# A change to a kernel

A Trainium2 kernel in raw Bass. Each change is traced through the code before it is run; then its result is given, and at the end why.

## The inputs

From the reference program:

~~~python
D_MODEL = 2048
BATCH = 1
SEQ = 512
DEPTH = 1
D_MIX = D_MODEL
WIDTH_A = D_MIX // 2
WIDTH_B = D_MIX - WIDTH_A
CHUNK = 128
HEADS_A = 8
DH_A = WIDTH_A // HEADS_A
HEADS_B = 16
DH_B = WIDTH_B // HEADS_B
Q_BLOCK = 128
EPS = 1e-6
SPLIT_SIZES = (WIDTH_A, WIDTH_A, WIDTH_A, WIDTH_B, WIDTH_B, WIDTH_B, WIDTH_B, HEADS_B)
D_IN = sum(SPLIT_SIZES)
DEPTH_2 = 2
GRID_W = 64
CTX_LEN = 256
GLA_HEADS = 4
GLA_DK = 256
GLA_DV = 256
GLA_KEY_W = GLA_HEADS * GLA_DK
GLA_VAL_W = GLA_HEADS * GLA_DV
GLA_GATE_RANK = 16
GLA_TAU = 16.0
GLA_CHUNK = 64
CONV_W = D_MODEL // 2
CONV_K = 3
POOL_W = D_MODEL
POOL_WINDOWS = (2, 4, 8, 16)
POOL_GROUP = POOL_W // len(POOL_WINDOWS)
E_SIZES = (GLA_KEY_W, GLA_VAL_W, GLA_GATE_RANK, GLA_GATE_RANK, GLA_KEY_W, GLA_VAL_W,
           CONV_W, CONV_W, CONV_W, CONV_W)
E_IN = sum(E_SIZES)
E_STATE_COLS = GLA_KEY_W + GLA_VAL_W + 2 * GLA_GATE_RANK
E_MIX = GLA_VAL_W + CONV_W
O_IN = 2 * POOL_W
LN_EPS = 1e-5
_drawn_inputs = setup_inputs
def setup_inputs(seed=0):
    out = dict(first_inputs(seed))
    for name, value in second_inputs(seed + 1).items():
        if name != "x":
            out[name + "_2"] = value
    return out
def setup_inputs(seed=0):
    import zlib
    import numpy as np
    out = dict(_drawn_inputs(seed))
    spreads = {}
    factors = {'b_ada': 4.917,
     'ln_v_b': 8.0,
     'ctx_2': 8.0,
     'c_ctx_2': 8.0,
     'b_ada_2': 6.424,
     'w_gate_f_2': 8.0,
     'b_gate_f_2': 8.0,
     'w_gate_b_2': 8.0,
     'b_gate_b_2': 8.0,
     'gla_norm_w_2': 47.913,
     'pool_scale_2': 46.305}
    for name, (base, spread) in spreads.items():
        noise = np.random.default_rng([zlib.crc32(name.encode()), seed]).standard_normal(out[name].shape)
        drawn = base * np.exp(spread * noise) if base else spread * noise
        out[name] = jnp.asarray(drawn.astype(out[name].dtype))
    for name, factor in factors.items():
        out[name] = (out[name] * factor).astype(out[name].dtype)
    return out
~~~

## The kernel

This version passes the check below. Parts that the changes do not touch are left out, as marked.

~~~python
import numpy as np
import concourse.bass as bass
from concourse import mybir
P = 128
D = 2048
S = 512
SC = 256
KT = D // P
GC = 512
NT = S // P
NTC = SC // P
EPS, LN_EPS = 1e-6, 1e-5
ALPHA = float(np.float32(4.0 ** 0.25))
# ... lines 14 to 16 left out
GRID_R, GRID_W = 8, 64
# ... lines 18 to 22 left out
def plan():
    g = []
    def add(name, w, col, n, mode, operand, kt=KT, tile0=0, tok=S, width=GC):
# ... lines 26 to 53 left out
    first = {}
    kc = 0
    for n, x in enumerate(g):
        x["kc"] = kc
        kc += x["kt"] if x["name"] != "va" else 0
        first.setdefault(x["name"], n)
# ... lines 60 to 66 stand in the diff
    return g, first, total
GROUPS, FIRST, CHUNKS = plan()
DVE_EVAC = ("wo1", "wo2", "wo3", "xp", "pool")
N_START = 8
VEC = {}
# ... lines 72 to 74 left out
    VEC[_n] = _at
# ... lines 76 to 82 left out
assert KT in [T_HEAD + sum(T_LEVEL[:n + 1]) for n in range(len(LEVELS))]
def first_use(operand):
    return next(n for n, x in enumerate(GROUPS) if x["operand"] == operand)
# ... lines 86 to 88 left out
def split_behind(n, t):
    g = GROUPS[n]
    if g["name"] == "gb" and g["i"] == 1 and t < 12:
        return [(1, t)]
    if g["name"] == "egb" and g["i"] == 1 and (t < 4 or t >= 8):
        return [(4, t)]
    if g["name"] == "gt" and g["i"] == 3:
        return [(6, t)]
    if g["name"] == "pool" and g["i"]:
        return [(7, 4 * (g["i"] - 1) + t)]
    return []
# ... lines 100 to 103 left out
def early(n):
    if n and GROUPS[n - 1]["operand"] == GROUPS[n]["operand"] or GROUPS[n]["name"] in ("cr", "pool"):
        return 0
    if GROUPS[n]["operand"] in LAST_TILES:
        return LAST_STEPS
    return min(GROUPS[n]["kt"], KT - 4)
# ... lines 110 to 114 left out
TMP = 0
AT_X_TOK, AT_START, AT_WS_RAW = 0, 8192, 16384
AT_RSTD_X, AT_PARK = 6144, 6656
# ... lines 118 to 124 stand in the diff
    2048, 2560, 3072, 7168, 8192, 9216, 10240, 11264, 13312, 15360, 15872)
AT_CONV, CONV_SLOTS = 3072, 7
AT_ROWS, AT_GATE = 2048, 4352
AT_OUT = 8704
ARENA = 17408
class Build:
    def __init__(self, nc, A, out):
        self.nc, self.A, self.out = nc, A, out
        f32, f32r, u8 = mybir.dt.float32, mybir.dt.float32r, mybir.dt.uint8
        def sb(name, shape, dt=f32):
            return nc.alloc_sbuf_tensor(name, shape, dt)
        self.op_hi = sb("op_hi", [P, KT, S], f32r)
        self.op_lo = sb("op_lo", [P, KT, S], f32r)
        self.Y = sb("Y", [P, KT, S])
# ... lines 139 to 141 left out
        self.a_raw = sb("a_raw", [P, 2, 2, GC])
        self.acc = sb("acc", [P, 2, 2, GC])
        self.const = sb("const", [P, N_CONST])
        self.masks = sb("masks", [P, len(LEVELS), P], u8)
        self.vec = sb("vec", [P, NVEC])
# ... lines 147 to 152 stand in the diff
        self.ident, self.ones = c[:, 0:P], c[:, P:2 * P]
        self.tri_gt, self.tri_lt = c[:, 2 * P:3 * P], c[:, 3 * P:4 * P]
        self.causal, self.eye2 = c[:, 4 * P:5 * P], c[:, 5 * P:6 * P]
# ... lines 156 to 162 left out
        self.bank_free = [self.sem("even_banks_free"), self.sem("odd_banks_free")]
# ... lines 164 to 167 left out
    def at(self, word, *shape):
        n = 1
        for k in shape:
            n *= k
        assert word + n <= ARENA, (word, shape)
        v = self.arena[:, word:word + n]
        if len(shape) == 2:
            v = v.rearrange("p (a b) -> p a b", a=shape[0])
        if len(shape) == 3:
            v = v.rearrange("p (a b c) -> p a b c", a=shape[0], b=shape[1])
        return v
    def sem(self, name):
        if name not in self.sems:
            self.sems[name] = self.nc.alloc_semaphore(name)
        return self.sems[name]
# ... lines 183 to 201 left out
def sync_program(B, sp):
    A, sem, at = B.A, B.sem, B.at
# ... lines 204 to 231 left out
        sp.wait_ge(sem("scaled"), 4 * m)
        sp.dma_start(B.x_sp, B.Y[:, :, :]).then_inc(sem("spilled"), 16)
    def weights(n, m, r=0):
# ... lines 235 to 240 left out
        first = k_tile(g, 2 * m) - g["tile0"]
# ... lines 242 to 258 left out
        before = n and GROUPS[n - 1]["part"] is not None
# ... lines 260 to 285 left out
        sp.dma_start(at(AT_XRES, 4, S), B.x_sp[:, 4 * i:4 * i + 4, :]).then_inc(sem("residual_in"), 16)
# ... lines 287 to 316 left out
    def head_turn(i):
        g = GROUPS[FIRST["beside"]]
        for m in range(KT):
# ... lines 320 to 322 left out
            cols = slice(col, col + GC) if isinstance(i, int) else bass.ds(i * 2 * GC + col, GC)
# ... lines 324 to 355 left out
    for n, name in enumerate(names):
# ... lines 357 to 376 left out
        if name == "f":
            sp.wait_ge(sem("op_tile"), KT)
            sp.wait_ge(sem("va_used"), 4 * SLABS)
            for r, v in enumerate(("ln_v_g", "ln_v_b")):
                sp.dma_start(at(TMP, 2, 1024)[:, r, :], A[v].to_broadcast([P, 1024])).then_inc(sem("ln_rows_in"), 16)
# ... lines 382 to 388 left out
        if name in ("wo1", "wo2", "wo3"):
            residual(n)
        if name == "wo1" and g["i"] == 3:
            sp.dma_start(at(AT_CTOK, NTC, D), A["ctx_2"][0].rearrange("(n p) d -> p n d", p=P)).then_inc(sem("ctx_in"), 16)
# ... lines 393 to 403 stand in the diff
        sp.dma_start(dst[32:33, d, :], B.A[b][0:1, cols]).then_inc(signal, 16)
N_ROW_LOADS = 12
LAG = 3
def pool_program(B, pool):
    nc, sem, at = B.nc, B.sem, B.at
# ... lines 409 to 417 left out
    pool.wait_ge(B.bank_free[n % 2], n // 2 + 1)
# ... lines 419 to 430 left out
    A, sem = B.A, B.sem
# ... lines 432 to 458 left out
def scalar_program(B, act):
    nc, sem, at, ps, Y = B.nc, B.sem, B.at, B.ps, B.Y
    ACT = mybir.ActivationFunctionType
    f32 = mybir.dt.float32
    Act = nc.scalar.activation
    def high_tile(c, width):
# ... lines 465 to 467 left out
        if c >= RING:
            act.wait_ge(sem("w_used"), c - RING + 1)
        Act(B.w_hi[:, c % RING, 0:width], B.w_raw[:, raw, c % 2, 0:width], ACT.Copy).then_inc(sem("hi_done"), 1)
    def step(n, t):
        c, k, width = GROUPS[n]["kc"], GROUPS[n]["kt"], GROUPS[n]["width"]
        after = GROUPS[n + 1]["width"] if n + 1 < len(GROUPS) else 0
        if t < k - 4:
            high_tile(c + 4 + t, width)
        elif after:
            high_tile(c + 4 + t, after)
# ... lines 478 to 484 stand in the diff
                    if t % 2 == 0:
                        act.wait_ge(B.w_in[raw], r * 16 + 16 * (t // (2 * RAW) + 1))
                    act.wait_ge(sem("w_used"), r * 8 + (t - RING + 1))
                    Act(B.w_hi[:, t % RING, 0:width], B.w_raw[:, raw, t % 2, 0:width],
                        ACT.Copy).then_inc(sem("hi_done"), 1)
        else:
# ... lines 491 to 496 stand in the diff
            if g["name"] == "gb" and t in (0, 8):
                act.wait_ge(sem("tmp_free"), tmp_uses(n) + t // 8)
            if g["name"] == "egb" and t == 0:
                act.wait_ge(sem("tmp_free"), tmp_uses(n) + 1)
            if g["name"] == "egb" and k >= 8:
# ... lines 502 to 504 left out
            if g["name"] == "pool" and t == 0:
                act.wait_ge(B.bank_free[(n - 1) % 2], (n - 1) // 2 + 1)
            high_operand(k)
    def high_operand(k):
        Act(B.op_hi[:, k, :], Y[:, k, :], ACT.Copy).then_inc(sem("op_high"), 1)
# ... lines 510 to 517 left out
            high_tile(GROUPS[n]["kc"] + 4 + t, GC)
# ... lines 519 to 524 left out
    def split_hi(operand, src, tok=S, tiles=KT, ready=None):
        if operand:
            last = max(x["kc"] + x["kt"] for x in GROUPS if x["operand"] == operand - 1)
            act.wait_ge(sem("w_used"), last)
        for t in range(tiles):
            Act(B.op_hi[:, t, 0:tok], src(t), ACT.Copy).then_inc(sem("op_high"), 1)
            if 4 <= t < 4 + early(first_use(operand)):
# ... lines 532 to 548 stand in the diff
                act.wait_ge(sem("x_turned"), 4 * j + 4)
            k = 4 * m + j
            if j >= 2:
                act.wait_ge(sem("squares_summed"), k - 1)
            Act(sqr[:, j % 2, :], Y[:, 4 * j:4 * j + 4, :].rearrange("p a b -> p (a b)"),
                ACT.Square).then_inc(sem("squared"), 1)
        act.wait_ge(sem("variance"), m + 1)
        r = at(AT_RSTD if m else AT_RSTD_X, 1, S)[:, 0, :]
# ... lines 557 to 574 stand in the diff
    Act(B.vec[:, :], ps[:, 0, 0:NVEC], ACT.Copy)
    nc.scalar.drain()
    Act(B.vec[:, 0:48], B.vec[:, 0:48], ACT.Silu).then_inc(sem("vec_ready"), 1)
# ... lines 578 to 584 stand in the diff
            act.wait_ge(sem("modulated"), k + 1)
            Act(B.op_hi[:, k, :], slab_input(B, slab)[:, t, :], ACT.Copy).then_inc(sem("op_high"), 1)
    for c in range(4):
        high_tile(c, GROUPS[FIRST["f"]]["width"])
    for n, g in enumerate(GROUPS):
# ... lines 590 to 606 left out
                act.wait_ge(sem("parked"), SLABS)
# ... lines 608 to 613 left out
        bank = 4 * (n % 2)
        free = B.bank_free[n % 2]
        if name not in DVE_EVAC:
            act.wait_ge(sem("w_used"), g["kc"] + g["kt"])
# ... lines 618 to 655 left out
        if name == "ck":
            Act(at(AT_KC, NTC, 1024)[:, :, i * GC:(i + 1) * GC], ps[:, bank:bank + 2, :], ACT.Copy).then_inc(free, 1)
        if name == "cv":
            Act(at(AT_VC, NTC, 1024)[:, :, i * GC:(i + 1) * GC], ps[:, bank:bank + 2, :], ACT.Copy).then_inc(free, 1)
# ... lines 660 to 662 left out
        if name == "r":
            act.wait_ge(sem("gates_cleared"), 2)
            Act(B.arena[0:32, AT_RT:AT_RT + S], ps[0:32, bank, :], ACT.Copy).then_inc(free, 1)
        if name == "ek":
            Act(Y[:, 4 * i:4 * i + 4, :], banks, ACT.Copy).then_inc(free, 1)
        if name == "eq":
            Act(Y[:, 8 + 4 * i:12 + 4 * i, :], banks, ACT.Copy, scale=DK ** -0.5).then_inc(free, 1)
        if name == "ev":
            Act(at(AT_VE, NT, 1024)[:, :, i * GC:(i + 1) * GC], banks, ACT.Copy).then_inc(free, 1)
        if name == "gt":
            Act(at(AT_GATE, KT, S)[:, 4 * i:4 * i + 4, :], banks, ACT.Silu).then_inc(free, 1)
# ... lines 674 to 696 stand in the diff
    nc, sem, at, ps, Y = B.nc, B.sem, B.at, B.ps, B.Y
    ACT = mybir.ActivationFunctionType
    Act = nc.scalar.activation
    logit, p_t = at(AT_LOGIT, 2, S), at(AT_PT, 2, S)
    kc = GROUPS[attention_first(k)]["kc"]
# ... lines 702 to 712 left out
                act.wait_ge(sem("w_used"), i * 16 + (c - RING + 1))
# ... lines 714 to 734 left out
        act.wait_ge(sem("w_used"), i * 16 + (kc + KT))
# ... lines 736 to 748 left out
    nc, sem, at, ps = B.nc, B.sem, B.at, B.ps
    ACT = mybir.ActivationFunctionType
    Act = nc.scalar.activation
# ... lines 752 to 755 left out
    Act(tc, tc, ACT.Exp, scale=-1.0)
    nc.scalar.drain()
    Act(tc, tc, ACT.Ln, bias=1.0).then_inc(sem("ctx_log"), 1)
# ... lines 759 to 765 left out
def gla_scalar(B, act):
    nc, sem, at, ps, Y = B.nc, B.sem, B.at, B.ps, B.Y
    ACT = mybir.ActivationFunctionType
    Act = nc.scalar.activation
# ... lines 770 to 772 left out
    first = FIRST["beside"]
    kc = GROUPS[first]["kc"]
# ... lines 775 to 786 left out
                act.wait_ge(sem("w_used"), i * 32 + (c - RING + 1))
# ... lines 788 to 790 left out
            act.wait_ge(sem("w_used"), i * 32 + (kc + KT * (k + 1)))
# ... lines 792 to 804 left out
        Act(tmp, tmp, ACT.Exp, scale=-1.0)
        high_to(6)
        nc.scalar.drain()
        Act(tmp, tmp, ACT.Ln, bias=1.0).then_inc(sem("g_log"), 1)
# ... lines 809 to 841 left out
        Act(at(AT_R, 1, S), at(AT_R, 1, S), ACT.Exp, scale=-0.5).then_inc(sem("o_deviation"), 1)
# ... lines 843 to 845 left out
def tensor_program(B, pe):
    nc, sem, at, ps, Y = B.nc, B.sem, B.at, B.ps, B.Y
    f32 = mybir.dt.float32
    mm = nc.tensor.matmul
    def turn(out, src, rows=P):
        return nc.tensor.transpose(out, src, B.ident[0:rows, 0:rows])
# ... lines 852 to 857 left out
    def tile_products(g, n, slot, t, taken=None, left=None):
        bank = 4 * (n % 2)
        k = k_tile(g, t)
        first, last_t = t == 0, t == g["kt"] - 1
        hi, lo = B.w_hi[:, slot, :], B.w_lo[:, slot, :]
        if g["mode"] == "T":
            w, tok = g["width"], g["tok"]
            for j in range((w + P - 1) // P):
# ... lines 866 to 871 stand in the diff
                cols = slice(j * P, j * P + m)
                mm(dst, hi[:, cols], B.op_hi[:, k, 0:tok], start=first, stop=False)
                mm(dst, hi[:, cols], B.op_lo[:, k, 0:tok], start=False, stop=False)
                last = mm(dst, lo[:, cols], B.op_hi[:, k, 0:tok], start=False, stop=last_t)
# ... lines 876 to 885 left out
    def group(n, r=None):
        g = GROUPS[n]
        c = lambda v, per: v if r is None else r * per + v
        if n >= 2:
            pe.wait_ge(B.bank_free[n % 2], c(n // 2, 1))
        pending = n >= 2 and GROUPS[n - 2]["part"] is not None
        taken = c(ordinal(n - 1), 2) if pending else None
        hook = n >= 1 and GROUPS[n - 1]["part"] is not None
        for t in range(g["kt"]):
# ... lines 895 to 915 stand in the diff
            pe.wait_ge(sem("squared"), 4 * m + j + 1)
            for t in range(4):
                last = mm(ps[:, 7, :], B.ones, sqr[:, j % 2, t, :], start=j + t == 0, stop=j + t == 6)
            last.then_inc(sem("squares_summed"), 1)
# ... lines 920 to 924 left out
        last = turn(ps[:, 0, r * P:r * P + k], rows[0:k, r, :], k)
# ... lines 926 to 936 left out
        last = turn(ps[:, 5 + h // 4, h % 4 * P:(h % 4 + 1) * P], at(AT_WS_RAW, HEADS_A, P)[:, h, :])
# ... lines 938 to 942 left out
            pe.wait_ge(sem("parked"), slab)
        else:
            pe.wait_ge(sem("variance"), 1)
# ... lines 946 to 1005 left out
    run(F["ev"], 1)
    gla_tensor(B, pe, tile_products)
# ... lines 1008 to 1015 stand in the diff
    run(F["gt"] + 2, 1)
# ... lines 1017 to 1032 stand in the diff
    mm = nc.tensor.matmul
    for n in (FIRST["v"], FIRST["v"] + 1):
        pe.wait_ge(B.bank_free[n % 2], n // 2 + 1)
    o = ordinal(FIRST["v"] + 2)
# ... lines 1037 to 1052 left out
def attention_tensor(B, pe, k, tile_products):
    nc, sem, at, ps = B.nc, B.sem, B.at, B.ps
    mm = nc.tensor.matmul
# ... lines 1056 to 1058 left out
    with pe.Fori(0, 2) as i:
# ... lines 1060 to 1063 left out
            tile_products(g, 0, (g["kc"] + t) % RING, t, left=left if t == 0 else None).then_inc(sem("w_used"), 1)
# ... lines 1065 to 1070 left out
        for s in range(18):
            if s < 16:
                pair, half, b = s // 8, s // 4 % 2, s % 4
# ... lines 1074 to 1102 left out
def context_tensor(B, pe):
    nc, sem, at, ps = B.nc, B.sem, B.at, B.ps
    mm = nc.tensor.matmul
# ... lines 1106 to 1109 left out
    pe.wait_ge(sem("normed"), 4)
# ... lines 1111 to 1119 left out
    for d in range(2):
        for t in range(NTC):
            for c in range(2):
                bank = 4 * d + 2 * t + c
# ... lines 1124 to 1138 left out
def gla_tensor(B, pe, tile_products):
    nc, sem, at, ps = B.nc, B.sem, B.at, B.ps
    mm = nc.tensor.matmul
# ... lines 1142 to 1148 left out
    kc = GROUPS[FIRST["beside"]]["kc"]
    with pe.Fori(0, GLA_HEADS) as i:
# ... lines 1151 to 1159 left out
                tile_products(g, 0, (kc + used) % RING, t, left=left if t == 0 else None).then_inc(sem("w_used"), 1)
# ... lines 1161 to 1211 left out
        for a in range(2):
            cols = slice(a * P, (a + 1) * P)
# ... lines 1214 to 1226 left out
def vector_program(B, dve):
    nc, sem, at, ps, Y = B.nc, B.sem, B.at, B.ps, B.Y
    ALU, AX = mybir.AluOpType, mybir.AxisListType
    f32 = mybir.dt.float32
    V = nc.vector
# ... lines 1232 to 1234 left out
            dve.wait_ge(sem("w_used"), c - RING + 1)
        V.tensor_tensor(B.w_lo[:, c % RING, 0:width], B.w_raw[:, c // 2 % RAW, c % 2, 0:width],
                        B.w_hi[:, c % RING, 0:width].bitcast(f32), ALU.subtract).then_inc(sem("lo_done"), 1)
    def part_tile(n, t):
# ... lines 1239 to 1249 left out
        for v, first in enumerate(vectors):
            col = B.vec[:, first + t:first + t + 1]
            sums = B.acc[:, o % 2, v, :]
# ... lines 1253 to 1257 left out
    def step(n, t):
        g = GROUPS[n]
        after = GROUPS[n + 1]["width"] if n + 1 < len(GROUPS) else 0
        if t < g["kt"] - 4:
            low_tile(g["kc"] + 4 + t, g["width"])
        elif after:
            low_tile(g["kc"] + 4 + t, after)
        if g["part"] is not None and g["name"] != "f":
            part_tile(n, t)
        if g["name"] == "egb":
            for j in range(8):
                if CONV_AT[j] == (g["i"], t):
                    conv_tile(j)
    def begun(n):
        return POOL_STEPS if n and GROUPS[n - 1]["name"] == "xp" else early(n)
    def ahead(n):
        g = GROUPS[n]
        c, k, width, part = g["kc"], g["kt"], g["width"], g["part"]
# ... lines 1276 to 1282 stand in the diff
                    dve.wait_ge(sem("hi_done"), r * 8 + (x + 1))
                    dve.wait_ge(sem("w_used"), r * 8 + (x - RING + 1))
                    V.tensor_tensor(B.w_lo[:, x % RING, 0:width], B.w_raw[:, x // 2 % RAW, x % 2, 0:width],
                                    B.w_hi[:, x % RING, 0:width].bitcast(f32), ALU.subtract).then_inc(sem("lo_done"), 1)
        else:
# ... lines 1288 to 1293 stand in the diff
        dve.wait_ge(sem(f"conv_in_{j}"), 16)
        dve.wait_ge(sem("conv_gate"), j + 1)
        x = at(AT_CONV, CONV_SLOTS, 4, S)[:, j % CONV_SLOTS, :, :]
        u, v = (x[:, k, :].rearrange("p (r w) -> p r w", w=GRID_W) for k in (1, 2))
        tap = [B.vec[:, VEC["conv"] + 8 * k + j:VEC["conv"] + 8 * k + j + 1] for k in range(3)]
# ... lines 1299 to 1303 left out
        V.scalar_tensor_tensor(out=v[:, :, 1:], in0=u[:, :, :-1], scalar=tap[0], in1=v[:, :, 1:],
                               op0=ALU.mult, op1=ALU.add)
        V.drain()
        V.scalar_tensor_tensor(out=v[:, :, :-1], in0=u[:, :, 1:], scalar=tap[2], in1=v[:, :, :-1],
                               op0=ALU.mult, op1=ALU.add)
# ... lines 1309 to 1316 left out
    def put_part(part, sums, col):
        bias = B.vec[:, VEC["b_ada"] + 4 * part:VEC["b_ada"] + 4 * part + 4]
# ... lines 1319 to 1322 left out
    def split_lo(t, src, tok=S, signal=True):
        V.tensor_tensor(B.op_lo[:, t, 0:tok], src, B.op_hi[:, t, 0:tok].bitcast(f32), ALU.subtract)\
            .then_inc(sem("op_tile"), 1)
    def last_use(operand):
        return max(x["kc"] + x["kt"] for x in GROUPS if x["operand"] == operand)
    def modulate(operand, shift, scale, src, tok=S, ready=None):
        if operand:
            dve.wait_ge(sem("w_used"), last_use(operand - 1))
        buf = at(TMP, 4, S)
        base = modulated(operand)
        V.drain()
        n = first_use(operand)
        for t in range(KT + 2):
            if t < KT:
                if t >= 4:
                    dve.wait_ge(sem("op_tile"), KT * operand + t - 3)
                if ready:
                    ready(t)
                V.tensor_scalar(buf[:, t % 4, 0:tok], src(t), B.mod[:, scale + t:scale + t + 1],
                                B.mod[:, shift + t:shift + t + 1], ALU.mult, ALU.add).then_inc(sem("modulated"), 1)
            if t >= 2:
                u = t - 2
                dve.wait_ge(sem("op_high"), KT * operand + u + 1)
                dve.wait_ge(sem("modulated"), base + u + 1)
                split_lo(u, buf[:, u % 4, 0:tok], tok)
                if 4 <= u < 4 + early(n):
                    step(n, u - 4)
    def low_operand(operand, k):
        dve.wait_ge(sem("op_high"), split_count(operand, k))
# ... lines 1352 to 1355 left out
    def last_tiles(operand):
        n = first_use(operand)
        step(n, 0)
# ... lines 1359 to 1375 stand in the diff
    def norm_chunk(j):
# ... lines 1377 to 1382 stand in the diff
        sums = B.acc[:, slab % 2, :, :].rearrange("p v c -> p (v c)")
        col = B.vec[:, VEC["c"] + kt:VEC["c"] + kt + 1]
# ... lines 1385 to 1392 left out
    def slab_columns(slab):
        dve.wait_ge(sem("start_summed"), slab + 1)
        k = SLAB * slab
        bias = B.vec[:, VEC["b_ada"]:VEC["b_ada"] + 32].rearrange("p (v c) -> p v c", v=2)[:, :, k:k + SLAB]
        mod = B.mod[:, 0:32].rearrange("p (v c) -> p v c", v=2)[:, :, k:k + SLAB]
        V.tensor_tensor(mod, ps[:, 7, 0:2 * SLAB].rearrange("p (v c) -> p v c", v=2), bias, ALU.add)
        V.drain()
        V.scalar_tensor_tensor(out=B.mod[:, 16 + k:16 + k + SLAB], in0=B.mod[:, 16 + k:16 + k + SLAB], scalar=1.0,
                               in1=B.vec[:, VEC["norm_g"] + k:VEC["norm_g"] + k + SLAB], op0=ALU.add, op1=ALU.mult)
# ... lines 1402 to 1405 left out
            dve.wait_ge(sem("op_high"), SLAB * (slab - 1))
# ... lines 1407 to 1417 left out
        dve.wait_ge(sem("op_high"), k + 1)
# ... lines 1419 to 1427 left out
        V.drain().then_inc(sem("parked"), 1)
# ... lines 1429 to 1443 left out
                dve.wait_ge(sem("squares_summed"), 4)
                V.tensor_scalar(at(AT_RSTD_X, S), ps[:, 7, :], 1.0 / D, EPS, ALU.mult, ALU.add)\
                    .then_inc(sem("variance"), 1)
            if kt == 14:
                dve.wait_ge(sem("deviation"), 1)
# ... lines 1449 to 1465 left out
    def scaled(m):
        def ready(t):
            if t % 4 == 0:
                if m != 1 and t < 12:
                    norm_chunk(t // 4 + 1)
                dve.wait_ge(sem("scaled"), 4 * (m - 1) + t // 4 + 1)
        return ready
    y_tile = lambda t: Y[:, t, :]
    for c in range(4):
        low_tile(c, GROUPS[FIRST["f"]]["width"])
    for n, g in enumerate(GROUPS):
# ... lines 1477 to 1488 left out
        bank = 4 * (n % 2)
        free = B.bank_free[n % 2]
        banks = ps[:, bank:bank + 4, :]
        if name in DVE_EVAC:
            dve.wait_ge(sem("w_used"), g["kc"] + g["kt"])
# ... lines 1494 to 1546 left out
        if name in TMP_USERS:
# ... lines 1548 to 1552 left out
            V.tensor_tensor(Y[:, t:t + 4, :], Y[:, t:t + 4, :], at(TMP, 4, S), ALU.mult).then_inc(sem("tmp_free"), 1)
            if name in ("gb", "egb") and i == 1:
                V.drain().then_inc(sem("mixer_out"), 1)
# ... lines 1556 to 1593 stand in the diff
            context_vector(B, dve)
            modulate(3, 48, 64, y_tile, ready=scaled(1))
        if name == "xp":
# ... lines 1597 to 1599 left out
        if name == "pool":
            if i == 0:
                m = FIRST["gt"] + 3
                for k in (m - 1, m):
                    dve.wait_ge(B.bank_free[k % 2], k // 2 + 1)
# ... lines 1605 to 1613 left out
    nc, sem, at, ps, Y = B.nc, B.sem, B.at, B.ps, B.Y
    ALU, AX = mybir.AluOpType, mybir.AxisListType
    V = nc.vector
    logit, neg_f, f_col, o_tok = at(AT_LOGIT, 2, S), at(AT_NEGF, 2, S), at(AT_FQ, NT, HEADS_B), at(AT_OTOK, 2, NT, P)
    kc = GROUPS[attention_first(k)]["kc"]
# ... lines 1619 to 1629 left out
                dve.wait_ge(sem("w_used"), i * 16 + (c - RING + 1))
# ... lines 1631 to 1671 left out
    nc, sem, at, ps = B.nc, B.sem, B.at, B.ps
    ALU = mybir.AluOpType
    V = nc.vector
    dve.wait_ge(sem("ctx_log"), 1)
    tc, la, kc = at(AT_TC, 8, GC), at(AT_LAC, 8, GC), at(AT_KC, NTC, 1024)
    for b in range(0, 8, 4):
        V.scalar_tensor_tensor(out=la[:, b:b + 4, :], in0=ps[:, b:b + 4, :], scalar=0.0, in1=tc[:, b:b + 4, :],
                               op0=ALU.min, op1=ALU.subtract)
# ... lines 1680 to 1687 left out
def gla_vector(B, dve):
    nc, sem, at, ps, Y = B.nc, B.sem, B.at, B.ps, B.Y
    ALU = mybir.AluOpType
    V = nc.vector
# ... lines 1692 to 1698 left out
    kc = GROUPS[FIRST["beside"]]["kc"]
    dve.sem_inc(sem("heads_done"), 1)
    with dve.Fori(0, GLA_HEADS) as i:
# ... lines 1702 to 1707 left out
                dve.wait_ge(sem("w_used"), i * 32 + (c - RING + 1))
# ... lines 1709 to 1715 left out
        V.scalar_tensor_tensor(out=tmp, in0=ps[:, 4:8, :], scalar=0.0, in1=tmp, op0=ALU.min, op1=ALU.subtract)
# ... lines 1717 to 1731 left out
        sums = at(AT_G, 2, 2, S)
# ... lines 1733 to 1810 left out
def pool_vector(B, dve, i, banks, free, step):
    nc, sem, at, Y = B.nc, B.sem, B.at, B.Y
    ALU = mybir.AluOpType
    V = nc.vector
# ... lines 1815 to 1818 left out
    sums = at(AT_ROWS, 4, (GRID_R + 1) * GRID_W).rearrange("p a (r w) -> p a r w", w=GRID_W)
# ... lines 1820 to 1837 left out
        last = V.scalar_tensor_tensor(out=out[:, :, r, :], in0=out[:, :, r, :], scalar=1.0 / (b - a),
                                      in1=g[:, :, r, :], op0=ALU.mult, op1=ALU.subtract)
# ... lines 1840 to 1843 left out
    B = Build(nc, A, out)
# ... lines 1845 to 1861 left out
def constants():
# ... lines 1863 to 1870 left out
    for h in LEVELS:
        pair = (row // (2 * h) == col // (2 * h)) & (row // h != col // h)
# ... lines 1873 to 1891 left out
~~~

## The check

Each version is built for the chip and then run in the instruction-level simulator with its race detector on. The run must end, and the outputs must be finite and agree with the reference within bounds. A version can fail by a data race, a semaphore race, a deadlock, NaN or inf, wrong values, a read of memory that it has not written, or a refusal by the build. The simulator fills memory that was never written with NaN and refuses most reads of bytes that still belong to an earlier tile.

## Change 1, to the kernel above

~~~diff
--- before.py
+++ after.py
@@ -60,7 +60,7 @@
     total = kc
     part = 8
     for start, count in ((first["f"], 7), (first["gb"], 5), (first["ck"], 2), (first["r"], 6),
-                         (first["egb"] + 1, 8)):
+                         (first["egb"] + 1, 5), (first["xp"] + 1, 3)):
         for j in range(count):
             g[start + j]["part"] = part
             part += 1
@@ -118,7 +118,9 @@
 START_RING, SLABS, SLAB = 6, 4, 4
 AT_VA, AT_K, AT_V, AT_WST, AT_BS, AT_F, AT_FQ = 2048, 6144, 10240, 14336, 15360, 16384, 16896
 AT_NEGF, AT_LOGIT, AT_PT, AT_OTOK, AT_QST, AT_KST = 2048, 3072, 4096, 5120, 14336, 15360
-AT_XRES, AT_SQ, AT_RSTD, AT_SUM = 2048, 4096, 8192, 12544
+AT_XRES, AT_SQ, AT_RSTD, AT_SUM, AT_QSUM = 2048, 4096, 8192, 12544, 13568
+AT_MR, AT_SHIFT, AT_MEAN, AT_MSQ = 6144, 6656, 7168, 7680
+SHIFT_AT, SHIFTED_AT, SQUARED_AT, SCALED_AT = 3, 5, 9, 13
 AT_CTOK, AT_KC, AT_VC, AT_RC, AT_WGC = 8704, 8704, 10752, 12800, 13056
 AT_LAC, AT_TC, AT_STO = 0, 4096, 13056
 AT_RT, AT_WG, AT_VE, AT_ST, AT_VH, AT_G, AT_E, AT_M, AT_AM, AT_R, AT_QB = (
@@ -147,6 +149,7 @@
         self.mod = sb("mod", [P, 144 + 32])
         self.bf = sb("bf", [P, 1])
         self.small = sb("small", [P, 96])
+        self.eps = sb("eps", [P, 1])
         self.arena = sb("arena", [P, ARENA])
         self.ps = nc.alloc_psum_tensor("ps", [P, 8, GC], f32)
         c = self.const
@@ -393,11 +396,12 @@
         if name == "cr":
             sp.wait_ge(sem("gates_cleared"), 1)
             gate_weights(B, sp, at(AT_WGC, 2, 1024), slice(0, 1024), sem("ctx_gates_in"))
-    for t in range(NT):
-        sp.wait_ge(sem("out_rows"), t + 1)
-        sp.dma_start(B.out[0, t * P:(t + 1) * P, :], at(AT_OUT, 2, D)[:, t % 2, :]).then_inc(sem(f"out_done_{t % 2}"), 16)
-    for k in range(2):
-        sp.wait_ge(sem(f"out_done_{k}"), 16 * NT // 2)
+    for j in range(4):
+        sp.wait_ge(sem("out_rows"), j + 1)
+        cols = slice(j * GC, (j + 1) * GC)
+        sp.dma_start(B.out[0].rearrange("(t p) d -> p t d", p=P)[:, :, cols], at(AT_OUT, NT, D)[:, :, cols])\
+            .then_inc(sem("out_done"), 16)
+    sp.wait_ge(sem("out_done"), 64)
 def gate_weights(B, sp, dst, cols, signal):
     for d, (w, b) in enumerate((("w_gate_f_2", "b_gate_f_2"), ("w_gate_b_2", "b_gate_b_2"))):
         sp.dma_start(dst[16 * d:16 * d + 16, d, :], B.A[w][0][:, cols]).then_inc(signal, 16)
@@ -478,7 +482,8 @@
     def ahead(n):
         c, k, width = GROUPS[n]["kc"], GROUPS[n]["kt"], GROUPS[n]["width"]
         after = GROUPS[n + 1]["width"] if n + 1 < len(GROUPS) else 0
-        if k == KT and after == width and not early(n) and not split_behind(n, 0):
+        if k == KT and after == width and not early(n) and not split_behind(n, 0) \
+                and GROUPS[n]["name"] != "wo3":
             with act.Fori(0, 2) as r:
                 for t in range(c + 4, c + 12):
                     raw = t // 2 % RAW
@@ -491,6 +496,7 @@
             for t in range(early(n), k):
                 step(n, t)
                 split_beside(n, t)
+                group_squares(n, t)
     def split_beside(n, t):
         g = GROUPS[n]
         for operand, k in split_behind(n, t):
@@ -532,17 +538,13 @@
                 step(first_use(operand), t - 4)
     def from_mod(operand, tok=S, m=None):
         def src(t):
-            if m is not None and t % 4 == 0 and t < 12:
-                gains(m, t // 4 + 1)
             act.wait_ge(sem("modulated"), modulated(operand) + t + 1)
             return at(TMP, 4, S)[:, t % 4, 0:tok]
         split_hi(operand, src, tok)
-    def norm(m, chunks=4):
+    def norm(m):
         sqr = at(AT_SQ, 2, 2048)
         for j in range(4):
-            if m >= 2:
-                act.wait_ge(sem("centred"), 4 * (m - 2) + j + 1)
-            elif m == 1:
+            if m == 1:
                 n = FIRST["wo1"] + j
                 act.wait_ge(B.bank_free[n % 2], n // 2 + 1)
             if m == 0:
@@ -557,18 +559,56 @@
         Act(r, r, ACT.Ln)
         nc.scalar.drain()
         Act(r, r, ACT.Exp, scale=-0.5).then_inc(sem("deviation"), 1)
-        for j in range(chunks):
-            gains(m, j)
-    def gains(m, j):
-        gain = VEC["norm_g"] if m == 0 else VEC["final_g"] if m == 1 else VEC["ln_g"] + 16 * (m - 2)
-        act.wait_ge(sem("normed"), 4 * (m - 1) + j + 1)
-        for t in range(4 * j, 4 * j + 4):
-            scale = B.vec[:, gain + t:gain + t + 1]
-            if m < 2:
-                last = Act(Y[:, t, :], Y[:, t, :], ACT.Copy, scale=scale)
-            else:
-                b = VEC["ln_b"] + 16 * (m - 2) + t
-                last = Act(Y[:, t, :], Y[:, t, :], ACT.Identity, scale=scale, bias=B.vec[:, b:b + 1])
+        if m:
+            for j in range(4):
+                act.wait_ge(sem("normed"), j + 1)
+                for t in range(4 * j, 4 * j + 4):
+                    scale = B.vec[:, VEC["final_g"] + t:VEC["final_g"] + t + 1]
+                    last = Act(Y[:, t, :], Y[:, t, :], ACT.Copy, scale=scale)
+                last.then_inc(sem("scaled"), 1)
+    def group_squares(n, t):
+        g = GROUPS[n]
+        if g["name"] not in ("wo2", "wo3") or t != (SHIFTED_AT + 2 if g["i"] == 1 else SHIFTED_AT) or not g["i"]:
+            return
+        k, j = ("wo2", "wo3").index(g["name"]), g["i"] - 1
+        act.wait_ge(sem("centred"), 7 * k + j + 1)
+        if j:
+            act.wait_ge(sem("squares_added"), 3 * k + j)
+        Act(at(AT_SQ, 2048), Y[:, 4 * j:4 * j + 4, :].rearrange("p a b -> p (a b)"),
+            ACT.Square).then_inc(sem("tile_squared"), 1)
+    def last_squares(k):
+        act.wait_ge(sem("squares_added"), 3 * k + 3)
+        for t in range(4):
+            act.wait_ge(sem("centred"), 7 * k + 4 + t)
+            Act(at(AT_SQ, 4, S)[:, t, :], Y[:, 12 + t, :], ACT.Square).then_inc(sem("tile_squared"), 1)
+    def deviation(k):
+        act.wait_ge(sem("variance"), k + 3)
+        r = at(AT_RSTD, S)
+        Act(r, r, ACT.Ln, bias=B.eps[:, 0:1])
+        nc.scalar.drain()
+        Act(r, r, ACT.Exp, scale=-0.5).then_inc(sem("deviation"), 1)
+    def stream_gain(k, t):
+        g, b = (VEC[v] + 16 * k + t for v in ("ln_g", "ln_b"))
+        return Act(Y[:, t, :], Y[:, t, :], ACT.Identity, scale=B.vec[:, g:g + 1], bias=B.vec[:, b:b + 1])
+    def normed_operand():
+        n = first_use(5)
+        act.wait_ge(sem("w_used"), GROUPS[n]["kc"])
+        for t in range(KT):
+            act.wait_ge(sem("tile_normed"), t + 1)
+            if t >= 4:
+                act.wait_ge(sem("op_tile"), KT * 5 + t - 3)
+            x = at(TMP, 4, S)[:, t % 4, :]
+            Act(x, Y[:, t, :], ACT.Identity, scale=B.mod[:, 112 + t:113 + t], bias=B.mod[:, 96 + t:97 + t])
+            nc.scalar.drain()
+            Act(B.op_hi[:, t, :], x, ACT.Copy).then_inc(sem("op_high"), 1)
+            if t >= 4:
+                if t - 4 < early(n):
+                    step(n, t - 4)
+                last = stream_gain(0, t - 4)
+                if t % 4 == 3:
+                    last.then_inc(sem("scaled"), 1)
+        for t in range(12, KT):
+            last = stream_gain(0, t)
         last.then_inc(sem("scaled"), 1)
     row_loads(B, act)
     act.wait_ge(sem("columns"), 1)
@@ -578,7 +618,7 @@
     for t in range(KT):
         act.wait_ge(sem("turned"), t + 1)
         Act(Y[:, t, :], ps[:, 1 + t % 4, :], ACT.Copy).then_inc(sem("x_turned"), 1)
-    norm(0, 0)
+    norm(0)
     for slab in range(SLABS):
         for t in range(SLAB):
             k = SLAB * slab + t
@@ -674,23 +714,32 @@
         if name == "egb" and i == 1:
             act.wait_ge(sem("mixer_out"), 2)
             last_tiles(4)
+        if name in ("wo2", "wo3") and i == 3:
+            last_squares(name == "wo3")
+            deviation(name == "wo3")
         if name == "wo2" and i == 3:
-            norm(2, 1)
-            from_mod(5, m=2)
+            normed_operand()
         if name == "pool" and i == 3:
             act.wait_ge(free, n // 2 + 1)
             last_tiles(7)
-    norm(3)
-    for t in range(NT):
-        for j in range(4):
-            k = 4 * t + j
+    def out_taken(j):
+        for t in range(NT):
+            k = 4 * j + t
             act.wait_ge(sem("out_turned"), k + 1)
-            if t >= 2 and j == 0:
-                act.wait_ge(sem(f"out_done_{t % 2}"), 16 * (t // 2))
-            Act(at(AT_OUT, 2, D)[:, t % 2, j * GC:(j + 1) * GC], ps[:, k % 4, :], ACT.Copy).then_inc(sem("out_taken"), 1)
+            Act(at(AT_OUT, NT, D)[:, t, j * GC:(j + 1) * GC], ps[:, OUT_BANK + k % 4, :], ACT.Copy)\
+                .then_inc(sem("out_taken"), 1)
         nc.scalar.drain().then_inc(sem("out_rows"), 1)
+    for j in range(4):
+        for t in range(4 * j, 4 * j + 4):
+            act.wait_ge(sem("tile_normed"), KT + t + 1)
+            last = stream_gain(1, t)
+        last.then_inc(sem("scaled"), 1)
+        if j:
+            out_taken(j - 1)
+    out_taken(3)
+OUT_BANK = 4 * ((len(GROUPS) - 1) % 2)
 CONV_AT = [(0, 9), (0, 12), (0, 15), (1, 1), (1, 4), (1, 7), (1, 10), (1, 13)]
-MOD_OPERANDS = {0: 0, 2: 16, 3: 32, 5: 48}
+MOD_OPERANDS = {0: 0, 2: 16, 3: 32}
 def modulated(operand):
     return MOD_OPERANDS[operand]
 def attention_scalar(B, act, k):
@@ -866,6 +915,8 @@
                 m = min(P, w - j * P)
                 if left:
                     left(j)
+                if j == 2 and t == 0 and g["name"] in ("wo2", "wo3") and g["i"] == 2:
+                    pe.wait_ge(sem("shift_taken"), ("wo2", "wo3").index(g["name"]) + 1)
                 if j == 3 and taken is not None:
                     pe.wait_ge(sem("part_taken"), taken)
                 dst = ps[0:m, bank + j, 0:tok]
@@ -895,21 +946,31 @@
             pe.wait_ge(sem("lo_done"), c(g["kc"] + t + 1, 32))
             pe.wait_ge(sem("op_tile"), KT * g["operand"] + g["tile0"] + t + 1)
             tile_products(g, n, (g["kc"] + t) % RING, t, taken if t == 0 else None).then_inc(sem("w_used"), 1)
+            if g["name"] in ("wo2", "wo3") and g["i"] == 1 and t == SHIFT_AT:
+                pe.wait_ge(sem("shift_added"), ("wo2", "wo3").index(g["name"]) + 1)
+                mm(ps[:, 4 * ((n + 1) % 2) + 2, :], B.ones, at(AT_SUM, S), start=True, stop=True)\
+                    .then_inc(sem("shift_summed"), 1)
             if hook and t == 5:
                 o = ordinal(n)
                 pe.wait_ge(sem("part_tile"), c(KT * o, 2 * KT))
                 pe.wait_ge(B.bank_free[(n - 1) % 2], c((n - 1) // 2 + 1, 1))
                 reduce_parts((o - 1) % 2, ps[:, 4 * ((n + 1) % 2) + 3, :],
                              2 if ctx_part(GROUPS[n - 1]["part"]) else 1).then_inc(sem("part_summed"), 1)
-    def norm_sums(m):
-        if m >= 2:
-            name = ("wo2", "wo3")[m - 2]
-            for n in (FIRST[name] + 2, FIRST[name] + 3):
-                pe.wait_ge(B.bank_free[n % 2], n // 2 + 1)
-            pe.wait_ge(sem("tiles_added"), m - 1)
-            for t in range(2):
-                last = mm(ps[:, 3, :], B.ones, at(AT_SUM, 2, S)[:, t, :], start=t == 0, stop=t == 1)
-            last.then_inc(sem("summed"), 1)
+    def last_sums(k):
+        n = FIRST[("wo2", "wo3")[k]] + 3
+        bank = 4 * ((n + 1) % 2)
+        pe.wait_ge(B.bank_free[(n - 1) % 2], (n - 1) // 2 + 1)
+        pe.wait_ge(sem("squares_added"), 3 * k + 3)
+        mm(ps[:, bank, :], B.ones, at(AT_SUM, S), start=True, stop=False)
+        mm(ps[:, bank + 1, :], B.ones, at(AT_QSUM, S), start=True, stop=False)
+        for t in range(4):
+            pe.wait_ge(sem("centred"), 7 * k + 4 + t)
+            last = mm(ps[:, bank, :], B.ones, Y[:, 12 + t, :], start=False, stop=t == 3)
+            if t == 3:
+                last.then_inc(sem("summed"), 1)
+            pe.wait_ge(sem("tile_squared"), 7 * k + 4 + t)
+            last = mm(ps[:, bank + 1, :], B.ones, at(AT_SQ, 4, S)[:, t, :], start=False, stop=t == 3)
+        last.then_inc(sem("squares_summed"), 1)
     def norm_squares(m):
         sqr = at(AT_SQ, 2, 4, S)
         for j in range(4):
@@ -1008,8 +1069,7 @@
     run(F["egb"], 1)
     run(F["wo2"], 1)
     run(F["wo2"] + 2, 1)
-    norm_sums(2)
-    norm_squares(2)
+    last_sums(0)
     run(F["xp"], 1)
     run(F["xp"] + 2, 1)
     run(F["gt"], 1)
@@ -1017,16 +1077,15 @@
     for i in range(4):
         group(F["pool"] + i)
     run(F["wo3"], 2)
-    norm_sums(3)
-    norm_squares(3)
-    for t in range(NT):
-        for j in range(4):
-            k = 4 * t + j
-            pe.wait_ge(sem("scaled"), 4 * 2 + j + 1)
+    last_sums(1)
+    for j in range(4):
+        pe.wait_ge(sem("scaled"), 4 * 2 + j + 1)
+        for t in range(NT):
+            k = 4 * j + t
             if k >= 4:
                 pe.wait_ge(sem("out_taken"), k - 3)
             for q in range(4):
-                last = turn(ps[:, k % 4, q * P:(q + 1) * P], Y[:, 4 * j + q, t * P:(t + 1) * P])
+                last = turn(ps[:, OUT_BANK + k % 4, q * P:(q + 1) * P], Y[:, 4 * j + q, t * P:(t + 1) * P])
             last.then_inc(sem("out_turned"), 1)
 def mixer_tensor(B, pe, reduce_parts):
     nc, sem, at, ps, Y = B.nc, B.sem, B.at, B.ps, B.Y
@@ -1276,7 +1335,7 @@
         after = GROUPS[n + 1]["width"] if n + 1 < len(GROUPS) else 0
         before = GROUPS[n - 1]["part"] if n else None
         if k == KT and after == width and not begun(n) and part is None and before is None and g["name"] != "egb" \
-                and not split_behind(n, 0):
+                and not split_behind(n, 0) and g["name"] != "wo3":
             with dve.Fori(0, 2) as r:
                 for t in range(8):
                     x = c + 4 + t
@@ -1288,6 +1347,7 @@
             for t in range(begun(n), k):
                 step(n, t)
                 split_beside(n, t)
+                statistics_beside(n, t)
                 if before is not None and t == max(7, begun(n)):
                     take_part(before, ps[:, 4 * ((n + 1) % 2) + 3, :], ordinal(n))
     def conv_tile(j):
@@ -1359,17 +1419,95 @@
         for j, k in enumerate(LAST_TILES[operand]):
             step(n, 1 + j)
             low_operand(operand, k)
+    def residual_scaled(k, i):
+        x = at(AT_XRES, 4, S)
+        dve.wait_ge(sem("residual_in"), 16 * (4 * k + i + 1))
+        if not i:
+            V.tensor_scalar(x, x, ALPHA, None, ALU.mult)
+        else:
+            V.scalar_tensor_tensor(out=x, in0=x, scalar=ALPHA, in1=at(AT_SHIFT, 1, S).to_broadcast([P, 4, S]),
+                                   op0=ALU.mult, op1=ALU.add)
+        V.drain()
+    def add_tiles(sums, x, first=False):
+        s = at(sums, 2, S)
+        if first:
+            V.tensor_tensor(s, x[:, 0:2, :], x[:, 2:4, :], ALU.add)
+        else:
+            V.tensor_tensor(s, s, x[:, 0:2, :], ALU.add)
+            V.drain()
+            V.tensor_tensor(s, s, x[:, 2:4, :], ALU.add)
+        V.drain()
+    def add_pair(sums):
+        s = at(sums, 2, S)
+        V.tensor_tensor(s[:, 0, :], s[:, 0, :], s[:, 1, :], ALU.add)
+    def statistics_beside(n, t):
+        g = GROUPS[n]
+        if g["name"] not in ("wo2", "wo3"):
+            return
+        k, i = ("wo2", "wo3").index(g["name"]), g["i"]
+        if i == 1 and t == SHIFTED_AT:
+            shift, y = at(AT_SHIFT, 1, S), Y[:, 0:4, :]
+            dve.wait_ge(sem("shift_summed"), k + 1)
+            V.tensor_scalar(shift[:, 0, :], ps[:, 4 * ((n + 1) % 2) + 2, :], -1.0 / GC, None, ALU.mult)
+            V.drain().then_inc(sem("shift_taken"), 1)
+            V.tensor_tensor(y, y, shift.to_broadcast([P, 4, S]), ALU.add)
+            V.drain().then_inc(sem("centred"), 1)
+            add_tiles(AT_SUM, y, True)
+        if i and t == SQUARED_AT:
+            dve.wait_ge(sem("tile_squared"), 7 * k + i)
+            add_tiles(AT_QSUM, at(AT_SQ, 4, S), i == 1)
+            if i == 3:
+                add_pair(AT_SUM)
+                add_pair(AT_QSUM)
+            V.drain().then_inc(sem("squares_added"), 1)
+            if i == 3 and not k:
+                b, gain = (B.vec[:, VEC[v]:VEC[v] + 16] for v in ("ln_b", "ln_g"))
+                shift, scale = B.mod[:, 96:112], B.mod[:, 112:128]
+                V.tensor_tensor(B.small[:, 72:88], b, scale, ALU.mult)
+                V.drain()
+                V.tensor_tensor(shift, shift, B.small[:, 72:88], ALU.add)
+                V.tensor_tensor(scale, scale, gain, ALU.mult)
+                V.drain()
+        if t == SCALED_AT:
+            residual_scaled(k + 1, i)
+    def statistics(k):
+        n = FIRST[("wo2", "wo3")[k]] + 3
+        bank = 4 * ((n + 1) % 2)
+        mean, msq, r = (at(w, S) for w in (AT_MEAN, AT_MSQ, AT_RSTD))
+        dve.wait_ge(sem("summed"), k + 1)
+        V.tensor_scalar(mean, ps[:, bank, :], 1.0 / D, None, ALU.mult)
+        V.drain()
+        V.tensor_tensor(msq, mean, mean, ALU.mult)
+        V.drain()
+        dve.wait_ge(sem("squares_summed"), 8 + k + 1)
+        V.scalar_tensor_tensor(out=r, in0=ps[:, bank + 1, :], scalar=1.0 / D, in1=msq,
+                               op0=ALU.mult, op1=ALU.subtract).then_inc(sem("variance"), 1)
+        dve.wait_ge(sem("deviation"), k + 3)
+        V.tensor_tensor(at(AT_MR, S), mean, r, ALU.mult)
+        V.drain()
+    def norm_tiles(first, count):
+        y = Y[:, first:first + count, :]
+        V.tensor_tensor(y, y, at(AT_RSTD, 1, S).to_broadcast([P, count, S]), ALU.mult)
+        V.drain()
+        V.tensor_tensor(y, y, at(AT_MR, 1, S).to_broadcast([P, count, S]), ALU.subtract)
+        V.drain().then_inc(sem("tile_normed"), count)
+    def normed_operand():
+        n = first_use(5)
+        norm_tiles(0, 1)
+        norm_tiles(1, 1)
+        for p in range(KT // 2):
+            for t in (2 * p, 2 * p + 1):
+                dve.wait_ge(sem("op_high"), KT * 5 + t + 1)
+                split_lo(t, at(TMP, 4, S)[:, t % 4, :])
+                if t % 2 == 0 and p + 1 < KT // 2:
+                    norm_tiles(t + 2, 2)
+            for t in (2 * p - 4, 2 * p - 3):
+                if 0 <= t < early(n):
+                    step(n, t)
     def norm(m, chunks=4):
-        eps = EPS if m < 2 else LN_EPS
-        if m >= 2:
-            dve.wait_ge(sem("summed"), m - 1)
-            for j in range(4):
-                y = Y[:, 4 * j:4 * j + 4, :]
-                V.scalar_tensor_tensor(out=y, in0=ps[:, 3:4, :].to_broadcast([P, 4, S]), scalar=-1.0 / D, in1=y,
-                                       op0=ALU.mult, op1=ALU.add).then_inc(sem("centred"), 1)
         dve.wait_ge(sem("squares_summed"), 4 * m + 4)
         r = at(AT_RSTD if m else AT_RSTD_X, 1, S)
-        V.tensor_scalar(r[:, 0, :], ps[:, 7, :], 1.0 / D, eps, ALU.mult, ALU.add).then_inc(sem("variance"), 1)
+        V.tensor_scalar(r[:, 0, :], ps[:, 7, :], 1.0 / D, EPS, ALU.mult, ALU.add).then_inc(sem("variance"), 1)
         dve.wait_ge(sem("deviation"), m + 1)
         for j in range(chunks):
             norm_chunk(j)
@@ -1377,6 +1515,7 @@
         y = Y[:, 4 * j:4 * j + 4, :]
         V.tensor_tensor(y, y, at(AT_RSTD, 1, S).to_broadcast([P, 4, S]), ALU.mult).then_inc(sem("normed"), 1)
     V.memset(B.small[:, :], 0.0)
+    V.memset(B.eps[:, :], LN_EPS)
     ring = at(AT_START, START_RING, 1024)
     def accumulate(n):
         slab, kt = divmod(n, KT)
@@ -1556,38 +1695,44 @@
                 last_tiles(GROUPS[n + 1]["operand"])
         if name in ("wo1", "wo2", "wo3"):
             k = ("wo1", "wo2", "wo3").index(name)
-            dve.wait_ge(sem("residual_in"), 16 * (4 * k + i + 1))
             gate = 48 * k + 32
             x = at(AT_XRES, 4, S)
-            if k:
-                V.tensor_scalar(x, x, ALPHA, None, ALU.mult)
-                V.drain()
+            if not k:
+                dve.wait_ge(sem("residual_in"), 16 * (i + 1))
             for t in range(4):
                 f = 4 * i + t
                 last = V.scalar_tensor_tensor(out=Y[:, f, :], in0=ps[:, bank + t, :],
                                               scalar=B.mod[:, gate + f:gate + f + 1], in1=x[:, t, :],
                                               op0=ALU.mult, op1=ALU.add)
-            last.then_inc(free, 1)
-            if k:
+                if k and i == 3:
+                    last.then_inc(sem("centred"), 1)
+            if k and i == 3:
+                V.drain().then_inc(free, 1)
+            else:
+                last.then_inc(free, 1)
+            if k and i == 0:
                 V.drain()
-                pair = at(AT_SUM, 2, S)
-                if i == 0:
-                    V.tensor_tensor(pair, Y[:, 0:2, :], Y[:, 2:4, :], ALU.add)
-                else:
-                    for f in (4 * i, 4 * i + 2):
-                        V.tensor_tensor(pair, pair, Y[:, f:f + 2, :], ALU.add)
-                        V.drain()
-                if i == 3:
-                    V.drain().then_inc(sem("tiles_added"), 1)
+                s = at(AT_SUM, 2, S)
+                V.tensor_tensor(s, Y[:, 0:2, :], Y[:, 2:4, :], ALU.add)
+                V.drain()
+                add_pair(AT_SUM)
+                V.drain().then_inc(sem("shift_added"), 1)
+            if k and i in (1, 2):
+                V.drain().then_inc(sem("centred"), 1)
+                add_tiles(AT_SUM, Y[:, 4 * i:4 * i + 4, :])
             if name == "wo1" and i == 3:
                 def turned(t):
                     dve.wait_ge(sem("ctx_turned"), t + 1)
                 modulate(2, 144, 160, lambda t: ps[:, t % 4, 0:SC], SC, ready=turned)
+            if k and i == 3:
+                statistics(k - 1)
             if name == "wo2" and i == 3:
-                norm(2, 1)
-                modulate(5, 96, 112, y_tile, ready=scaled(2))
+                normed_operand()
             if name == "wo3" and i == 3:
-                norm(3)
+                norm_tiles(0, 1)
+                norm_tiles(1, 1)
+                for t in range(2, KT, 2):
+                    norm_tiles(t, 2)
         if name == "cr":
             norm(1)
         if name == "cv" and i == 1:
~~~

### Trace

1. Hunks in order.
- `plan`: parts become `egb`+1 (5) and `xp`+1 (3).
- Arena: new `AT_QSUM`, `AT_MR`, `AT_SHIFT`, `AT_MEAN`, `AT_MSQ`, and four step constants.
- `Build`: adds `eps`.
- sync: four column stores on `out_done`.
- ACT `ahead`: `wo3` is kept out of `Fori`, and `group_squares` is added.
- ACT `norm`: only m 0 and 1 remain. `last_squares`, `deviation`, `stream_gain` and `normed_operand` are new, and the output copies go by column from `OUT_BANK`.
- PE: `shift_taken` wait (i == 2), shift matmul (i == 1), `last_sums`, output turns by column.
- DVE: `wo3` is kept out of `Fori`. `statistics_beside`, `statistics`, `norm_tiles` and `normed_operand` are new, and the evacuation is rewritten.

2. Parts. The counts 7, 5, 2, 6, 5, 3 from 8 give 8 to 35. `egb`1 is 28, `wo2` 0..3 are 29..32, `xp` 1..3 are 33..35. Is part 31 (columns 124..127) in `mod` before the fold of `B.mod[:, 112:128]`? `take_part` runs at t = 7 of `wo2`3 and the fold at t = 9 on the same queue, with `V.drain()` calls between. That closes it. The gate of `wo3` uses columns 128..143, parts 32..35, all taken by `gt`0.

3. Arena words. XRES 2048..4095, SQ 4096..6143, MR 6144, SHIFT 6656, MEAN 7168, MSQ 7680, RSTD 8192..8703, SUM 12544..13567, QSUM 13568..14591. None overlap. `AT_OUT` takes 8704 + 8192 = 16896, under 17408. It covers SUM and QSUM, but its writes follow `tile_normed`. DVE raises that after waiting on `summed` and `squares_summed`, so PE has read both by then. `gt` overwrites SQ, MR and RSTD from 4352. Its products need all op_tile counts of operand 5, the last of which DVE raises after its last `norm_tiles`.

4. Semaphore totals.
- `centred` per k: one at SHIFTED_AT, one each after i = 1 and 2, four at i = 3, so 7. The waits 7k+1, 7k+2, 7k+3 and 7k+4+t match.
- `tile_squared`: 3 + 4 = 7. `squares_added`: 3.
- `squares_summed`: 8 from m = 0, 1, then 9 and 10, matching `8 + k + 1`.
- `variance` and `deviation` reach 3 and 4.
- `scaled` in the operand pass: t = 7, 11, 15 and the tail, so 4. PE then waits 9..12.

5. `last_sums(0)` writes banks `bank`, `bank + 1` of the half that `xp`0 will use. Can `xp`0 overwrite them before DVE reads? `xp`0 first waits for op_tile 5·16+1, raised by `split_lo` after `statistics` on DVE, whose PSUM reads precede a `V.drain()`. Ordered. Hook sums use `+3`, so they do not meet these banks.

6. Output. Turns go to `OUT_BANK + k % 4`, the half of the last group. `scaled` 9 follows that group's evacuation, and `out_taken` k-3 guards reuse. Each column block is drained before `out_rows`. The stores read other columns than later copies write. Closed.

7. New operands. `bias=B.eps[:, 0:1]` is a [P, 1] pointer in SBUF, written by a DVE memset long before `deviation`. `scalar_tensor_tensor` in `statistics` has one PSUM input. Both are legal. The shift is the mean of the first 512 features, and `q/D - mean²` is the variance of the shifted data, so the arithmetic holds.

8. Shift matmul in `wo2`. At i = 1, t = 3, PE waits `shift_added` 1, raised after the drained evacuation of i = 0. It writes `4 * ((n + 1) % 2) + 2` and DVE reads it at t = 5. Group i = 2 waits `shift_taken` 1 at j = 2. With `run(F["wo2"], 1)` and `run(F["wo2"] + 2, 1)` each group has its own trace, so both conditions are emitted where meant.

9. `wo3` is issued by the unchanged `run(F["wo3"], 2)`. Is it unrolled? The body of `run` is left out. `group(n, r=None)` computes `r * per + v`, with 32 for `lo_done` (two groups of 16) and 1 for `bank_free`: one pair of groups per value of r. For `wo2` the calls of `run` with 1 stand where pairs differ: `wo2`0 has no part two groups back and `wo2`2 has. The four `wo3` groups carry no parts and are uniform in the old code. This fits a hardware loop of two trips whose body is traced once, for n = `wo3`0 and `wo3`1. ACT and DVE have had `wo3` removed from their own `Fori`; PE has no such edit.

10. Follow the loop. The tests on `g["i"]` are Python tests at trace time. i == 1 is true for the second body group, so the wait and matmul run at r = 0 and again at r = 1, in what is really `wo3`3. i == 2 is never traced, so the `shift_taken` wait is absent.
- r = 0: `shift_added` is 2 after `wo3`0, and the matmul is right. Without the `shift_taken` wait, `wo3`2 tile 0 still needs a `lo_done` that DVE raises at t = 12 of `wo3`1, after the shift read at t = 5. This part is ordered indirectly.
- r = 1: `shift_added` ≥ 2 passes at once. After t = 3 of `wo3`3, PE writes bank `4 * ((n + 1) % 2) + 2`, the third bank of `wo3`2.

11. What orders that write against DVE's evacuation of `wo3`2? DVE has made `wo3`3 tiles 0..3 at t = 12..15 of `wo3`2, before evacuating. PE can finish t = 3 with those alone, and `wo3`3 waits only for the bank_free of `wo3`1. DVE reads `ps[:, bank + t, :]` of `wo3`2 in the same window. No wait joins them. The matmul also reads `AT_SUM` while `add_tiles(AT_SUM, ...)` rewrites it after that evacuation. PSUM takes no arbitration: a TensorE write and a VectorE read of one bank and quadrant collide, as the Trainium skill's page on PSUM states. The values of tile 10 could be lost too.

12. Remaining doubt: the residual loads. DVE now waits `residual_in` at t = 13, inside the group, where the old wait stood at evacuation. Whether sync issues the load early enough lies in lines left out, so no finding rests there.

13. Weighing. The counts and the arena close. The fault is the per-group conditions put in a PE body that `run(F["wo3"], 2)` appears to loop. The second shift matmul is then unordered against the `wo3`2 evacuation, and the detector would report it before any output is compared. The weak point is the unseen `run`: if it unrolls two pairs in Python, every new access checked is ordered and the version would pass, with the `bank + 2` reuse closed by `shift_taken`. The calling pattern favours the loop, so a data race is the forecast.

Verdict before the run: it fails with a data race (chance of passing: 42 in 100).

### Result

The version deadlocked.

~~~text
DeadlockException: Deadlock detected!
simulate(): machine quiescent with 7 timeline(s) still parked — deadlock:
  Core 0: DVE waits for ACT, ACT waits for PE, PE waits for DVE.
  The program has branches, so an instruction said to be still to come may never run.
  Core 0: DVE is stuck at I-10421 (TensorTensor, kernel.py:1434): tile_squared (Sem217) is 0 and must be >= 1. ACT I-4881 (Activation, kernel.py:583) would add 1, but comes 50 instructions after I-4770, where ACT is stuck; 10 more instructions would add to it.
  Core 0: ACT is stuck at I-4770 (Activation, kernel.py:493): w_used (Sem174) is 654 and must be >= 655. PE I-20278 (Matmult, kernel.py:926) would add 1, but comes 12 instructions after I-20266, where PE is stuck; 241 more instructions would add to it.
  Core 0: PE is stuck at I-20266 (EventSemaphore, just before kernel.py:924): lo_done (Sem129) is 654 and must be >= 655. DVE I-10426 (TensorTensor, kernel.py:1295) would add 1, but comes 4 instructions after I-10421, where DVE is stuck; 225 more instructions would add to it.
  Core 0: SP is stuck at I-1599 (DMACopy, kernel.py:259): part_tile (Sem123) is 362 and must be >= 364. DVE I-10429 (TensorScalarPtr, kernel.py:1315) would add 1, but comes 6 instructions after I-10421, where DVE is stuck; 85 more instructions would add to it.
  ... the rest is left out
~~~

## Trying a fix

DVE waits at line 1434 for `tile_squared` 1; ACT's next increment is line 583, in `last_squares`. With 10 more (three there, three from `wo3`'s squares, four last), all three `wo2` calls of `group_squares` are absent. The new ACT condition `GROUPS[n]["name"] != "wo3"` leaves `wo2` groups 1 to 3 in `act.Fori`, whose line 493 holds ACT; only the unrolled branch calls `group_squares`. DVE unrolls `wo2` because its parts are set. So DVE stops at t = 9, PE lacks `lo_done` 655, and ACT lacks `w_used` 655. The repair must emit those squares, so `wo2` is unrolled on ACT. The message is cut. The same slip likely stands in `run(F["wo3"], 2)`: one looped PE body would repeat the i == 1 matmul and omit the i == 2 wait, so it becomes two single pairs.

~~~diff
--- before.py
+++ after.py
@@ -484,5 +484,5 @@
         after = GROUPS[n + 1]["width"] if n + 1 < len(GROUPS) else 0
         if k == KT and after == width and not early(n) and not split_behind(n, 0) \
-                and GROUPS[n]["name"] != "wo3":
+                and GROUPS[n]["name"] not in ("wo2", "wo3"):
             with act.Fori(0, 2) as r:
                 for t in range(c + 4, c + 12):
@@ -1077,5 +1077,6 @@
     for i in range(4):
         group(F["pool"] + i)
-    run(F["wo3"], 2)
+    run(F["wo3"], 1)
+    run(F["wo3"] + 2, 1)
     last_sums(1)
     for j in range(4):
~~~

ACT now squares `wo2` tiles at t = 7, 5, 5, behind `centred` 1, 2, 3, and DVE finds its counts at t = 9; `tile_squared` totals seven per k. Separate PE pairs give `wo3` one shift matmul and its `shift_taken` wait, the form already used for `wo2`. The statistics, normalisation and column output have not yet run, and the residual timing and the part ordinals past `xp` 0 rest on left-out lines. Those risks weigh less than the two closed faults. Chance of passing: 77 in 100.

The patched version passed the check.

The run confirms the `wo2` hunk; the patched version was not run on a chip. That hunk cures the hang and keeps the change's early squares. The `run(F["wo3"], 2)` hunk guessed at left-out lines, and no run tested it alone. PE's 1 + 241 increments are 2 + 32 + 64 + 64 + 16 + 64 with `wo3` unrolled, taking four tiles per `pool` group, so "two closed faults" likely counts one that was absent.

## Why change 1 failed

An increment exists only if the builder reaches its line, and each engine's builder chooses its branch alone. ACT's test has no part term, while DVE's has `part is None`. Before the change, the squares stood in `norm(2)`, called outside `ahead`, so the choice moved no statistics count. A chip would hang too: the Trainium skill's page on debugging hangs lists unsatisfiable semaphore waits as a cause.

The trace in hindsight. Step 4 is where the trace failed: "`tile_squared`: 3 + 4 = 7". It counted calls by reading `group_squares`, and assumed that its caller is reached for `wo2`. Step 1 had recorded that only `wo3` was kept out of ACT's `Fori`. Evaluating `k == KT and after == width and not early(n) and not split_behind(n, 0)` for `wo2` 1, and setting it beside DVE's `part is None`, would have shown that the engines take different branches.

Steps 9 to 11 inferred that `run(F["wo3"], 2)` is a hardware loop and built a race on that. No run bears this out, and the increments left to PE in the message fit unrolled groups, likely with four tiles in each `pool` group. The patched version splits that call, so its pass does not settle the point. Step 13 never considered the hang. Its sentence "The counts and the arena close" is false for the counts, and so is its claim that the version would pass if `run` unrolls: the missing increments stop it either way.

To carry over. When a change adds a hook to only one branch of a builder-time `if`, evaluate that condition for every group the hook serves, on each engine separately, before counting its semaphore increments.
